# A change to a kernel

A Trainium2 kernel in Tile. Each change is traced through the code before it is run; then its result is given, and at the end why.

## The inputs

From the reference program:

~~~python
D_MODEL = 2048
BATCH = 1
SEQ = 128
DEPTH = 2
DEC_BATCH = 1
DEC_SEQ = 256
PAST_LEN = 128
GRID_W = 64
HEAD_DIM = 128
N_Q_HEADS = 8
N_KV_HEADS = 2
Q_PER_KV = N_Q_HEADS // N_KV_HEADS
ATT_WIDTH = N_Q_HEADS * HEAD_DIM
KV_WIDTH = N_KV_HEADS * HEAD_DIM
HG_HEADS = 8
HG_DK = 128
HG_DV = 128
HG_KW = HG_HEADS * HG_DK
HG_VW = HG_HEADS * HG_DV
IN_AB = ATT_WIDTH + 2 * KV_WIDTH + 3 * HG_KW + 2 * HG_VW
MIX_WIDTH = ATT_WIDTH + HG_VW
N_AB_LAYERS = (DEPTH + 1) // 2
N_C_LAYERS = DEPTH // 2
POOL_WINDOWS = (2, 4, 8, 16)
POOL_GROUP = D_MODEL // len(POOL_WINDOWS)
D_FF = 4 * D_MODEL
Q_BLOCK = 128
HG_CHUNK = 16
ROPE_THETA = 10000.0
ROPE_HALF = HEAD_DIM // 2
EPS = 1e-6
N_MOD = 6
kernel_name = "hybrid_diffusion_prefix_ctx_step"
_drawn_inputs = setup_inputs
def setup_inputs(seed: int = 0) -> dict:
    key = jax.random.key(seed)
    ks = jax.random.split(key, 24)
    f32 = jnp.float32
    nrm = lambda k, shape, s=1.0: jax.random.normal(k, shape, f32) * s
    return {
        "x_prompt": nrm(ks[0], (BATCH, SEQ, D_MODEL)),
        "x_sample": nrm(ks[1], (DEC_BATCH, DEC_SEQ, D_MODEL)),
        "cache_k": nrm(ks[2], (DEC_BATCH, N_AB_LAYERS, PAST_LEN, N_KV_HEADS, HEAD_DIM)),
        "cache_v": nrm(ks[3], (DEC_BATCH, N_AB_LAYERS, PAST_LEN, N_KV_HEADS, HEAD_DIM)),
        "state_hgrn_fwd": nrm(ks[4], (DEC_BATCH, N_AB_LAYERS, HG_HEADS, HG_DK, HG_DV), 0.5),
        "state_hgrn_bwd": nrm(ks[5], (DEC_BATCH, N_AB_LAYERS, HG_HEADS, HG_DK, HG_DV), 0.5),
        "c": nrm(ks[6], (DEC_BATCH, D_MODEL)),
        "c_ctx": nrm(ks[7], (D_MODEL,)),
        "w_ada": nrm(ks[8], (DEPTH, D_MODEL, N_MOD * D_MODEL), 0.5 * D_MODEL ** -0.5),
        "b_ada": nrm(ks[9], (DEPTH, N_MOD * D_MODEL), 0.01),
        "norm_mix": 1.0 + nrm(ks[10], (DEPTH, D_MODEL), 0.02),
        "norm_mlp": 1.0 + nrm(ks[11], (DEPTH, D_MODEL), 0.02),
        "w_in_ab": nrm(ks[12], (N_AB_LAYERS, D_MODEL, IN_AB), D_MODEL ** -0.5),
        "w_out_ab": nrm(ks[13], (N_AB_LAYERS, MIX_WIDTH, D_MODEL), MIX_WIDTH ** -0.5),
        "q_norm": 1.0 + nrm(ks[14], (N_AB_LAYERS, HEAD_DIM), 0.02),
        "k_norm": 1.0 + nrm(ks[15], (N_AB_LAYERS, HEAD_DIM), 0.02),
        "hg_norm": 1.0 + nrm(ks[16], (N_AB_LAYERS, HG_DV), 0.02),
        "lb_raw": nrm(ks[17], (2, DEPTH + 1, HG_KW), 0.5),
        "w_pool": nrm(ks[18], (N_C_LAYERS, len(POOL_WINDOWS), POOL_GROUP, POOL_GROUP), POOL_GROUP ** -0.5),
        "pool_scale": 1.0 + nrm(ks[19], (N_C_LAYERS, D_MODEL), 0.1),
        "w_mlp_in": nrm(ks[20], (DEPTH, D_MODEL, D_FF), D_MODEL ** -0.5),
        "w_mlp_out": nrm(ks[21], (DEPTH, D_FF, D_MODEL), D_FF ** -0.5),
        "final_norm": 1.0 + nrm(ks[22], (D_MODEL,), 0.02),
    }
def setup_inputs(seed=0):
    import zlib
    import numpy as np
    out = dict(_drawn_inputs(seed))
    spreads = {}
    factors = {'cache_k': 6.935,
     'cache_v': 5.714,
     'state_hgrn_fwd': 21.756,
     'state_hgrn_bwd': 21.61,
     'norm_mix': 2.977,
     'norm_mlp': 4.92,
     'q_norm': 8.0,
     'k_norm': 7.897,
     'hg_norm': 8.0,
     'final_norm': 8.057,
     'pool_scale': 7.8}
    for name, (base, spread) in spreads.items():
        noise = np.random.default_rng([zlib.crc32(name.encode()), seed]).standard_normal(out[name].shape)
        drawn = base * np.exp(spread * noise) if base else spread * noise
        out[name] = __import__('jax').numpy.asarray(drawn.astype(out[name].dtype))
    for name, factor in factors.items():
        out[name] = (out[name] * factor).astype(out[name].dtype)
    return out
~~~

## The kernel

This version passes the check below. Parts that the changes do not touch are left out, as marked.

~~~python
from contextlib import ExitStack
import numpy as np
import concourse.bass as bass
import concourse.tile as tile
from concourse import mybir
from concourse._compat import with_exitstack
F32 = mybir.dt.float32
F32R = mybir.dt.float32r
U8 = mybir.dt.uint8
AF = mybir.ActivationFunctionType
ALU = mybir.AluOpType
PSUM = bass.MemoryType.PSUM
DRAM = bass.MemoryType.DRAM
AX = mybir.AxisListType
P = 128
D = 2048
KC = D // P
T = 384
TP = 128
TS = 256
STREAMS = ((0, 0, TP), (1, TP, TS))
DFF = 8192
HEADS = 8
EPS = 1e-6
WINDOWS = (2, 4, 8, 16)
BAND = P + max(WINDOWS) // 2
ATT_SCALE = P ** -0.5
LEVELS = (1, 2, 4, 8, 16, 32, 64)
COL_Q, COL_K, COL_V = 0, 1024, 1280
COL_HQ, COL_ZF, COL_ZB, COL_HI, COL_HG = 1536, 2560, 3584, 4608, 5632
SH1, SC1, G1, SH2, SC2, G2 = range(6)
FIRST = (((0,) * 4, (1,) * 4), (1, 1, 1, 1, 0, 0, 0, 1), (0, 1, 1, 1, 0, 1, 0, 1), (0, 1, 1, 1, 0, 1, 0, 1))
SPLIT_RING = 5
AHEAD = 4
PSRD = 2.4
LEAD = 6
WARM = (4, 3, 7)
WARM_START = 8
HY1 = 4.0
HY = (3.1, 3.1, 2.5, 3.1)
ED = 2.0
# ... lines 42 to 47 stand in the diff
    ident = np.eye(P, dtype=f)
    t = np.arange(P)
    masks = np.zeros((P, 1 + len(LEVELS), P), f)
    masks[:, 0] = ident
    for n, b in enumerate(LEVELS):
        same = (t[:, None] // (2 * b)) == (t[None, :] // (2 * b))
        other = (t[:, None] // b) != (t[None, :] // b)
        masks[:, n + 1] = same & other
    half = 64
    inv = (f(10000.0) ** (-np.arange(0, half, 2, dtype=f) / f(half))).astype(f)
    tok = np.arange(TS)
    ar = (tok // 64).astype(f)[:, None] * inv
    ac = (tok % 64).astype(f)[:, None] * inv
    ang = np.concatenate([ar, ar, ac, ac], axis=-1).astype(f)
    rope = np.stack([np.cos(ang).T, np.sin(ang).T], axis=1).astype(f)
    rot = np.zeros((P, P), f)
    for m in range(P):
        if (m // 32) % 2 == 0:
            rot[m + 32, m] = -1.0
        else:
            rot[m - 32, m] = 1.0
    sel = np.zeros((P, 6 + 2 * HEADS - 1), f)
    for v in range(2):
        sel[v::32, v] = 1.0
    for j in range(4):
        sel[32 * j, 2 + j] = 1.0
    sel[:, 6 + HEADS - 1] = 1.0
    fold = np.zeros((P, 2, 32), f)
    for b in range(4):
        for v in range(2):
            for j in range(4):
                for n in range(4):
                    fold[b * 32 + v * 16 + j * 4 + n, 0, v * 16 + b * 4 + n] = 1.0
    for b in range(2):
        for v in range(2):
            for n in range(8):
                fold[b * 16 + v * 8 + n, 1, v * 16 + b * 8 + n] = 1.0
    pool = np.zeros((P, len(WINDOWS), T + BAND), f)
    for g, w in enumerate(WINDOWS):
        for off, length in ((0, TP), (TP, TS)):
            full = np.zeros((length, length), f)
            for j in range(length):
                lo = min(max(j - w // 2, 0), length)
                hi = min(max(j + w - w // 2, 0), length)
                full[lo:hi, j] = f(1.0) / f(hi - lo)
                full[j, j] -= f(1.0)
            if length == TP:
                pool[:, g, :TP] = full
            else:
                pool[:, g, TP:T] = full[:P]
                pool[:, g, T:] = full[P:, TS - BAND:]
    return {"mats": np.concatenate([ident, rot, fold.reshape(P, -1), sel], axis=1),
            "tables": np.concatenate([masks.reshape(P, -1), rope.reshape(P, -1)], axis=1), "band": pool}
def view(base, dims, extra=0):
    return bass.AP(tensor=base.tensor, offset=base.offset + extra,
                   ap=[list(base.ap[0])] + [list(d) for d in dims])
class Model:
    def __init__(self, ctx, tc, a):
        self.ctx, self.tc, self.nc, self.a = ctx, tc, tc.nc, a
# ... lines 107 to 112 stand in the diff
        self.items.append({"kind": "w", "src": src, "shape": shape, "proc": proc, "pre": pre})
    def a_unit(self, src, shape, proc):
        self.items.append({"kind": "a", "src": src, "shape": shape, "proc": proc, "pre": None, "half": {}})
    def load(self, n):
        if n >= len(self.items) or "raw" in self.items[n] or self.items[n]["kind"] == "r":
            return
        it = self.items[n]
        raw = it.get("pool", self.raw_pool).tile([P, 2048], F32, name="raw", tag="raw")
        k = it["shape"][0]
        dst = raw.rearrange("p (k c) -> p k c", k=k)
        eng = self.nc.gpsimd if it.get("queue") else self.nc.sync
        eng.dma_start(dst[:, :k // 2] if it.get("one") else dst, it["src"])
        it["raw"] = raw
    def split_hi(self, j):
        n, half = divmod(j, 2)
        if n >= len(self.items) or j <= self.done_split:
            return
        it = self.items[n]
        if it["kind"] == "w" and n < self.n_start and not (it.get("one") and half):
            if self.live == SPLIT_RING:
                return
            self.live += 1
        self.done_split = j
        if it["kind"] == "r":
            return
        self.load(n)
        if it.get("one") and half:
            return
        k, c = it["shape"]
        raw = it["raw"][:, half * 1024:(half + 1) * 1024]
        if it["kind"] == "a":
            it["half"][half] = raw.rearrange("p (k c) -> p k c", k=k // 2)
            if "pool" not in it:
                it["proc"](half, it["half"][half])
            return
        sp = self.split_pool.tile([P, 2, 1024], F32R, name="sp", tag="sp")
        self.nc.scalar.activation(sp[:, 0], raw, AF.Copy)
        self.lows.append((sp, raw))
        it.setdefault("sp", {})[half] = sp.rearrange("p s (k c) -> p s k c", k=k // 2)
    def split_lo(self):
        while self.lows:
            sp, raw = self.lows.pop(0)
            self.nc.vector.tensor_tensor(sp[:, 1], raw, sp[:, 0].bitcast(F32), op=ALU.subtract)
    def flush(self):
        while self.pend:
            self.pend.pop(0)()
    def task(self, queue, gen, delay=0.0):
        self.queues[queue].append([gen, self.now + delay])
    def later_on(self, fn):
# ... lines 162 to 164 left out
        self.task("e", gen(), ED)
    def advance(self, q):
# ... lines 167 to 169 left out
        except StopIteration:
            q.pop(0)
# ... lines 172 to 178 left out
    def drain(self, *names):
        for name in names:
            while self.queues[name]:
                self.advance(self.queues[name])
    def drain_bg(self):
        self.drain("e", "h", "q")
    def run(self):
        self.done_split = -1
        self.lows = []
        self.live = 0
        for n in (0, 1, 2, 4, 3, 5):
            self.load(n)
        last_a = max(n for n, it in enumerate(self.items) if "pool" in it) - 3
        real = [it["kind"] == "w" and not (it.get("one") and half) for it in self.items for half in range(2)]
        for j in range(2 * len(self.items)):
# ... lines 194 to 210 left out
            it = self.items[n]
            if it["kind"] == "r":
                if half == 0:
                    self.flush()
                    if it["pre"]:
                        it["pre"]()
                    self.split_lo()
                    self.tick(0.0)
                    it["proc"](0, it["of"]["sp"][0])
                    self.live -= 1
                continue
            if it["kind"] == "a" or (it.get("one") and half):
                self.split_lo()
                if "pool" in it:
                    self.flush()
                    it["proc"](half, it["half"][half])
                continue
            if half == 0 and it["pre"]:
                self.flush()
                it["pre"]()
# ... lines 231 to 233 left out
            it["proc"](half, it["sp"][half])
            self.live -= n < self.n_start and not it.get("again")
# ... lines 236 to 246 left out
    def job(self, w, r0, c0, nk, mov, evac, pre=None, tail=False):
        st = {}
        nc = self.nc
        def make(u):
            def proc(half, sp):
                if u == 0 and half == 0:
                    st["ps"] = [self.acc.tile([P, 512], F32, name="acc", tag="acc") for _ in range(2)]
                g0 = u * 8 + half * 4
                if tail and u == nk - 1 and half == 1:
# ... lines 256 to 264 left out
                    self.pend.append(lambda: evac(st["ps"], (1,)))
# ... lines 266 to 268 left out
                if u == nk - 1 and half == 1:
                    self.pend.append(lambda: evac(st["ps"]))
# ... lines 271 to 280 left out
    def acc_pair(self):
        return [self.acc.tile([P, 512], F32, name="acc", tag="acc") for _ in range(2)]
    def start_units(self, w, specs, pre=None):
        tiles = {}
        def make(q, n):
            def proc(half, sp):
# ... lines 287 to 289 left out
                if q == 3:
                    self.pend.append(lambda: specs[n][1](tiles[n]))
            return proc
        return [self.quarter(w, specs[n][0], q, make(q, n), pre) for q in range(4) for n in range(len(specs))]
    def first_units(self, w, specs):
        tiles = {}
# ... lines 296 to 306 left out
        def make(s, n):
            def proc(half, sp):
                if n < 4:
                    tiles[n] = self.acc_pair()
                elif s == 0:
                    tiles[n] = [self.ps_s.tile([P, 512], F32, name="acc", tag="s"),
                                self.ps_bg.tile([P, 512], F32, name="acc", tag="bg")]
# ... lines 314 to 316 left out
                if n < 4:
                    self.pend.append(lambda: put_aside(s, n))
                elif s == last:
                    self.pend.append(lambda: specs[n][1](tiles[n]))
# ... lines 321 to 329 left out
        for s in range(last):
            units[5 * s]["pre"] = lambda: self.drain("f")
        units[5 * last]["pre"] = self.open_mix
        return units
    def job_tok(self, w, c0, evac):
        st = {}
        nc = self.nc
        def make(u):
            def proc(half, sp):
                if u == 0 and half == 0:
                    st["ps"] = [self.acc.tile([P, 512], F32, name="acc", tag="acc") for _ in range(3)]
# ... lines 341 to 352 left out
                if u == 1 and half == 1:
                    self.pend.append(lambda: evac(st["ps"]))
            return proc
        for u in range(2):
            src = w[u * 1024:(u + 1) * 1024, c0:c0 + 256].rearrange("(k p) c -> p k c", p=P)
            self.w_unit(src, (8, 256), make(u))
    def h_mov(self, kc):
        return self.hh[:, kc], self.hl[:, kc]
    def part(self, layer, which):
        return self.mods[:, layer * 6 + which]
    def ada_done(self, layer, which, chunk0, n, ps):
        nc = self.nc
        dst = self.part(layer, which)[:, chunk0:chunk0 + n]
        b = self.b_t[:, layer * 96 + which * 16 + chunk0:layer * 96 + which * 16 + chunk0 + n]
        nc.vector.tensor_tensor(dst, ps, b.unsqueeze(2).to_broadcast([P, n, 2]), op=ALU.add)
        if which in (SC1, SC2):
            g0 = (0 if which == SC1 else 32) + layer * 16 + chunk0
            g = self.gain_t[:, g0:g0 + n].unsqueeze(2).to_broadcast([P, n, 2])
            nc.vector.scalar_tensor_tensor(dst, dst, 1.0, g, op0=ALU.add, op1=ALU.mult)
        if which == G1 and layer == 1:
            g = self.gain_t[:, 80 + chunk0:80 + chunk0 + n].unsqueeze(2).to_broadcast([P, n, 2])
            nc.vector.tensor_tensor(dst, dst, g, op=ALU.mult)
    def ada_pe(self, layer, which, block, each=None, then=None):
        nc = self.nc
        st = {}
        c0 = which * D + block * 512
        def make(u):
            def proc(half, raw):
                if u == 0 and half == 0:
                    st["ps"] = self.ps_a.tile([P, 512], F32, name="psa", tag="a")
                for k in range(2):
                    kc = u * 4 + half * 2 + k
                    j = kc % 4
                    nc.tensor.matmul(st["ps"][32 * j:32 * j + 32], self.cpad[:, kc], raw[:, k],
                                     start=(u == 0), stop=(u == 3))
                if each:
                    each(2 * u + half)
                if layer == 0 and which in (SH1, SC1):
                    self.tick(0.5)
                if u == 3 and half == 1:
                    if layer == 0 and which in (SH1, SC1):
                        self.drain("f")
                    rows = self.small.tile([P, 512], F32, name="adarow", tag="adarow")
                    nc.scalar.activation(rows, st["ps"], AF.Copy)
                    if layer == 0 and which in (SH1, SC1):
                        self.task("f", finish(rows), PSRD)
                        if block == 0:
# ... lines 400 to 411 stand in the diff
            for i in range(4):
                nc.tensor.matmul(ps[:, i], rows[:, i * P:(i + 1) * P], self.sel[:, 0:2], start=True, stop=True)
            self.ada_done(layer, which, block * 4, 4, ps)
            if then:
                then()
            yield 0.0
        for u in range(4):
            src = self.a["w_ada"][layer, u * 512:(u + 1) * 512, c0:c0 + 512].rearrange("(k p) c -> p k c", p=P)
            self.a_unit(src, (4, 512), make(u))
            if layer == 0 and which in (SH1, SC1):
                self.items[-1]["pool"] = self.ada_pool
    def ada_first(self, which, part, each, then=None):
        nc = self.nc
        st = {}
        c0 = which * D + part * 256
        def make(u):
            def proc(half, raw):
                if u == 0 and half == 0:
                    st["ps"] = self.ps_a.tile([P, 512], F32, name="psa", tag="a")
                for k in range(4):
                    kc = u * 8 + half * 4 + k
                    nc.tensor.matmul(st["ps"][32 * k:32 * k + 32, :256], self.cpad[:, kc], raw[:, k],
                                     start=(kc < 4), stop=(kc >= 12))
                each(2 * u + half)
                self.tick(0.5)
                if u == 1 and half == 1:
                    self.drain("f")
                    rows = self.small.tile([P, 512], F32, name="adarow", tag="adarow")
                    nc.scalar.activation(rows[:, :256], st["ps"][:, :256], AF.Copy)
                    self.task("f", finish(rows), PSRD)
                    if part == 0:
                        self.drain("f")
            return proc
        def finish(rows):
            ps = self.ps_bg.tile([P, 2, 2], F32, name="psr", tag="bg")
            for i in range(2):
                nc.tensor.matmul(ps[:, i], rows[:, i * P:(i + 1) * P], self.sel[:, 0:2], start=True, stop=True)
            self.ada_done(0, which, part * 2, 2, ps)
            if then:
                if part == 0:
                    self.keep_busy(WARM_START)
                then()
            yield 0.0
        for u in range(2):
            src = self.a["w_ada"][0, u * 1024:(u + 1) * 1024, c0:c0 + 256].rearrange("(k p) c -> p k c", p=P)
            self.a_unit(src, (8, 256), make(u))
            self.items[-1]["pool"] = self.ada_pool
    def ada_fold(self, layer, which, n, k, folded):
        ps = self.ps_bg.tile([P, 32], F32, name="psr", tag="bg")
        self.nc.tensor.matmul(ps, folded[:k], self.fold[:k, n], start=True, stop=True)
        self.ada_done(layer, which, 0, KC, ps.rearrange("p (v k) -> p k v", v=2))
        yield 0.0
    def ada_dve(self, layer, which, block):
        nc = self.nc
        st = {}
        c0 = which * D + block * 1024
        def make(u):
# ... lines 469 to 475 stand in the diff
                        nc.vector.tensor_scalar(st["acc"][:, v], raw[:, 0], s, None, op0=ALU.mult)
                    else:
                        nc.vector.scalar_tensor_tensor(st["acc"][:, v], raw[:, 0], s, st["acc"][:, v],
                                                       op0=ALU.mult, op1=ALU.add)
                if kc == KC - 1:
                    self.task("f", finish(), 4.0)
# ... lines 482 to 490 stand in the diff
                    nc.tensor.matmul(psr[32 * j:32 * j + 32], self.ones[:, :32],
                                     st["acc"][:, v, cb * 512:(cb + 1) * 512], start=True, stop=True)
            rows = self.small.tile([P, 512], F32, name="adarow", tag="adarow")
            nc.scalar.activation(rows, psr, AF.Copy)
            at = block * 16
            nc.gpsimd.dma_start(folded[at:at + 16], rows[0::32].rearrange("j (n c) -> j n c", n=4))
            yield 6.0
            if block == 1:
                yield from self.ada_fold(layer, which, 1, 32, folded)
        for u in range(8):
            src = self.a["w_ada"][layer, u * 256:(u + 1) * 256, c0:c0 + 1024].rearrange("(k p) c -> p k c", p=P)
            self.a_unit(src, (2, 1024), make(u))
    def setup(self):
        nc, tc, ctx, a = self.nc, self.tc, self.ctx, self.a
        pool = lambda name, **k: ctx.enter_context(tc.tile_pool(name=name, **k))
        cp = self.cp = pool("const", bufs=1)
        self.small = pool("small", bufs=1)
        self.raw_pool = pool("rawp", bufs=RAW_RING)
        self.split_pool = pool("splitp", bufs=SPLIT_RING)
        self.hpool = pool("hp", bufs=1)
        self.acc = pool("acc", bufs=4, space=PSUM)
        self.ps_bg = pool("psbg", bufs=2, space=PSUM)
        self.ps_s = pool("pss", bufs=1, space=PSUM)
        self.ps_a = pool("psa", bufs=1, space=PSUM)
        dram = pool("spill", bufs=1, space=DRAM)
        self.x_spill = dram.tile([P, 3, D], F32, name="x_spill")
        self.x_kept = [dram.tile([P, KC, T], F32, name="x_kept") for _ in range(2)]
        self.early = ctx.enter_context(ExitStack())
        self.O = self.early.enter_context(tc.tile_pool(name="early", bufs=1, side="right")).tile(
            [P, HEADS, T], F32, name="O")
        self.start_ctx = ExitStack()
        sp = self.start_ctx.enter_context(tc.tile_pool(name="start", bufs=1, side="right"))
        self.tmp = sp
        self.ada_pool = self.start_ctx.enter_context(tc.tile_pool(name="adap", bufs=4, side="right"))
        mats = cp.tile([P, 2 * P + 64 + 6 + 2 * HEADS - 1], F32, name="mats")
        nc.sync.dma_start(mats, a["mats"])
        self.ident, self.rot, self.sel = mats[:, :P], mats[:, P:2 * P], mats[:, 2 * P + 64:]
        self.fold = mats[:, 2 * P:2 * P + 64].rearrange("p (n m) -> p n m", n=2)
        self.ones = cp.tile([P, P], F32, name="ones")
        nc.gpsimd.memset(self.ones, 1.0)
        self.eps = cp.tile([P, 1], F32, name="eps")
        nc.gpsimd.memset(self.eps, EPS)
# ... lines 533 to 548 left out
        def turn(out, t):
            n = out.shape[1]
            ps = self.ps_bg.tile([P, P], F32, name="pvec", tag="bg")
            nc.tensor.transpose(ps[:, :n], t, self.ident[:n, :n])
            nc.vector.tensor_copy(out, ps[:, :n])
        line = lambda x: x.rearrange("(n p) -> n p", p=P)
# ... lines 555 to 603 left out
    def spread_x(self):
        ps = self.ps_bg.tile([P, T], F32, name="pbc", tag="bg")
        self.spread(ps, self.ss)
# ... lines 607 to 621 left out
    def turn_x(self, kc):
        nc = self.nc
        x = self.xt[:, :, kc * P:(kc + 1) * P]
        ps = self.ps_bg.tile([P, 3, P], F32, name="px", tag="bg")
# ... lines 626 to 642 left out
    def make_h(self, *args):
        for _ in self.making(*args):
            pass
    def making(self, chunks, xn, sh, sc, act=False):
        nc = self.nc
        prev = None
        for n, kc in enumerate(list(chunks) + [None]):
# ... lines 650 to 675 left out
    def square_into(self, kcs, late=False):
        nc = self.nc
        add = self.nc.vector.tensor_tensor
        for kc in kcs:
            sq = self.sqp.tile([P, T], F32, name="sq", tag="sq", bufs=3)
            nc.scalar.activation(sq, self.x[:, kc], AF.Square)
            self.sqs.append(sq)
        if kcs[0] < 2 and len(self.sqs) == 2:
            self.sqacc = self.sqp.tile([P, T], F32, name="sqacc", tag="sqacc", bufs=1)
            add(self.sqacc, self.sqs.pop(0), self.sqs.pop(0), op=ALU.add)
        while kcs[0] > 1 and len(self.sqs) > (late or kcs[-1] == KC - 1):
            add(self.sqacc, self.sqacc, self.sqs.pop(0), op=ALU.add)
    def norm(self):
# ... lines 689 to 691 left out
        for b in range(3):
            for n, t in enumerate([self.sqacc] + self.sqs):
# ... lines 694 to 701 left out
        self.spread(pb, r)
        self.keep_busy(WARM[2])
        return pb
    def keep_busy(self, n):
        if n:
            ps = self.ps_bg.tile([P, P], F32, name="busy", tag="bg")
            for _ in range(n):
                self.nc.tensor.matmul(ps, self.ident, self.ident, start=True, stop=True)
    def spread(self, out, r):
        for b in range(3):
            self.nc.tensor.matmul(out[:, b * P:(b + 1) * P], r[:, b:b + 1].to_broadcast([P, P]), self.ident,
                                  start=True, stop=True)
# ... lines 714 to 719 left out
    def norm_h(self, layer, sh, sc):
        xn = self.normed(self.norm())
        self.new_h()
        self.task("h", self.keep_x(layer), 4.0)
        making = self.making(range(KC), xn, self.part(layer, sh), self.part(layer, sc), 1)
        for n in (6, 3, 3, 2, 2, 1):
            for _ in range(n):
# ... lines 727 to 733 left out
    def hgrn_jobs(self, pair, between=None):
        nc = self.nc
        w = self.a["w_in_ab"][0]
        st = {}
        def evac_z(d):
            def go(ps):
                if d == 0:
                    st["f"] = [self.hg.tile([P, 2, T], F32, name="f", tag="f", bufs=3) for _ in range(2)]
                sig = [self.sig() for _ in range(2)]
# ... lines 743 to 751 left out
        def evac_q(ps):
            st["q"] = [self.hg.tile([P, T], F32, name="hq", tag="hq", bufs=2) for _ in range(2)]
            sig = [self.sig() for _ in range(2)]
# ... lines 755 to 760 left out
        def evac_i(ps):
            self.drain("e", "h")
# ... lines 763 to 768 left out
            for o in range(2):
                self.task("h", self.hgrn_head(2 * pair + o, o, st), 1.5)
            self.task("h", self.hgrn_norm(pair))
        c = pair * 256
        specs = [(COL_ZF + c, evac_z(0)), (COL_ZB + c, evac_z(1)), (COL_HQ + c, evac_q)]
        if pair == 0:
            first = self.first_units(w, specs + [(COL_Q + 256 * p, self.q_evac(p)) for p in range(2)])
            for part in range(2):
                keep, self.items = self.items, []
                for which in (SC1, SH1):
                    each = lambda i, part=part, o=4 * (which == SH1): self.first_work(part, i + o)
                    self.ada_first(which, part, each, (lambda part=part: self.first_h(2 * part, 2 * part + 2))
                                   if which == SH1 else None)
                now, self.items = self.items, keep
                for it, n in zip(now, FIRST[0][part]):
                    self.items += first[:n]
                    del first[:n]
                    self.items.append(it)
            self.items.append(first.pop(0))
            for b in range(1, 4):
                keep, self.items = self.items, []
                for which in (SC1, SH1):
                    each = lambda i, b=b, o=8 * (which == SH1): self.start_work(b, i + o)
                    self.ada_pe(0, which, b, each, (lambda b=b: self.first_h(4 * b, 4 * b + 4))
                                if which == SH1 else None)
                now, self.items = self.items, keep
                for it, n in zip(now, FIRST[b]):
                    self.items.append(it)
# ... lines 797 to 805 left out
    def hgrn_head(self, h, o, st):
# ... lines 807 to 814 left out
        for d, at in ((0, 0), (1, 3)):
            nc.vector.tensor_scalar(A[:, at * T:(at + 1) * T], f[:, d], -1.0, 1.0, op0=ALU.mult, op1=ALU.add)
# ... lines 817 to 828 left out
        ps = self.ps_bg.tile([P, 3, P], F32, name="pl", tag="bg")
# ... lines 830 to 833 left out
        for n, b in enumerate(LEVELS):
            pl = self.ps_bg.tile([P, 3, P], F32, name="pl", tag="bg")
# ... lines 836 to 838 left out
            for at, par in ((0, 1), (2 * T + b, 0)):
                x = view(base, [[2 * b, T // b], [1, b]], at)
# ... lines 841 to 850 left out
        ps = self.ps_bg.tile([P, 4, P], F32, name="pl", tag="bg")
# ... lines 852 to 860 left out
        po = self.ps_bg.tile([P, 3, P], F32, name="po", tag="bg")
# ... lines 862 to 869 left out
        pt = self.ps_bg.tile([P, 2, P], F32, name="pst", tag="bg")
# ... lines 871 to 880 left out
    def hgrn_norm(self, pair):
# ... lines 882 to 885 left out
        for h in (2 * pair, 2 * pair + 1):
# ... lines 887 to 889 left out
            pb = self.ps_bg.tile([P, T], F32, name="pbh", tag="bg")
# ... lines 891 to 893 left out
    def gate_jobs(self, pair):
        nc = self.nc
        def evac(ps):
            sig = [self.sig() for _ in range(2)]
# ... lines 898 to 911 left out
    def q_evac(self, p):
        nc = self.nc
        def go(ps):
            sq = [self.hg.tile([P, T], F32, name="qsq", tag="qsq", bufs=2) for _ in range(2)]
# ... lines 916 to 918 left out
            self.task("q", rest(sq), QD)
        def rest(sq):
            pr = self.ps_bg.tile([P, 2, 3, 2], F32, name="pqs", tag="bg")
# ... lines 922 to 931 left out
    def qk_evac(self, dst, gain, new_k=False):
        nc = self.nc
        def go(ps):
            for o in range(2):
                nc.scalar.activation(dst[:, o], ps[o][:, :T], AF.Copy)
            self.task("q", norm())
        def norm():
            pr = self.ps_bg.tile([P, 512], F32, name="pqs", tag="bg")
# ... lines 940 to 949 left out
            for o in range(2):
                pb = self.ps_bg.tile([P, T], F32, name="pbh", tag="bg")
# ... lines 952 to 955 left out
            if new_k:
                pk = self.ps_bg.tile([P, 2, P], F32, name="pk", tag="bg")
# ... lines 958 to 965 left out
    def rope_into(self, dst):
        nc = self.nc
        for o in range(2):
            s = dst[:, o, TP:]
            pr = self.ps_bg.tile([P, TS], F32, name="prt", tag="bg")
# ... lines 971 to 976 left out
    def att_jobs(self):
        nc, a = self.nc, self.a
        w = a["w_in_ab"][0]
        def evac_v(ps):
# ... lines 981 to 984 left out
            ps = self.ps_bg.tile([P, 2, P], F32, name="pck", tag="bg")
# ... lines 986 to 1002 left out
    def scores(self, h):
# ... lines 1004 to 1007 left out
        s1 = self.ps_bg.tile([P, 512], F32, name="s1", tag="bg")
        s2 = self.ps_bg.tile([P, 512], F32, name="s2", tag="bg")
# ... lines 1010 to 1017 left out
        for n, (s, _) in enumerate(parts):
            nc.vector.tensor_reduce(mx[:, n:n + 1], s, axis=AX.X, op=ALU.max)
        nc.vector.scalar_tensor_tensor(mx, mx, -1.0, rs, op0=ALU.mult, op1=ALU.mult)
        for n, (s, e) in enumerate(parts):
            nc.scalar.activation(e, s, AF.Exp, bias=mx[:, n:n + 1], scale=rs[:, n:n + 1], accum_out=sm[:, n:n + 1])
        nc.vector.reciprocal(sm, sm)
        for n, (_, e) in enumerate(parts):
            nc.vector.tensor_scalar(e, e, sm[:, n:n + 1], None, op0=ALU.mult)
        return p
    def turned(self, p):
        nc, wk = self.nc, self.attp
        t1 = self.ps_s.tile([P, 2, 2, P], F32, name="t1", tag="s")
        t2 = self.ps_bg.tile([P, 3, P], F32, name="t2", tag="bg")
        for a in range(2):
            for b in range(2):
                nc.tensor.transpose(t1[:, b, a], p[:, a, b * P:(b + 1) * P], self.ident)
            nc.tensor.transpose(t2[:, a], p[:, a, 2 * P:T], self.ident)
        nc.tensor.transpose(t2[:, 2], p[:, 0, T:], self.ident)
        pt = wk.tile([P, 7, P], F32, name="probt", tag="probt", bufs=1)
        nc.scalar.activation(pt[:, 0:4], t1.rearrange("p a b c -> p (a b) c"), AF.Copy)
        nc.vector.tensor_copy(pt[:, 4:7], t2)
        return pt
    def values(self, h, pt):
        nc, g = self.nc, h // 4
        v = self.V[:, :, g * P:(g + 1) * P]
        po = self.ps_s.tile([P, T], F32, name="pov", tag="s")
        nc.tensor.matmul(po[:, :P], v[:, 0], pt[:, 6], start=True, stop=True)
        for b, kb in enumerate((1, 2, 3)):
            nc.tensor.matmul(po[:, P:], v[:, kb], pt[:, 2 * b:2 * b + 2].rearrange("p a c -> p (a c)"),
                             start=(b == 0), stop=(b == 2))
        nc.scalar.activation(self.mixB[:, 0, h], po, AF.Copy)
        nc.vector.tensor_tensor(self.mixB[:, 1, h], po, self.mixB[:, 0, h].bitcast(F32), op=ALU.subtract)
    def sig(self):
        return self.mixp.tile([P, T], F32, name="sig", tag="sig", bufs=2)
    def open_mix(self):
        self.drain("f")
        self.start_ctx.close()
        self.mix_ctx = ExitStack()
        self.mixp = self.mix_ctx.enter_context(self.tc.tile_pool(name="mixp", bufs=1, side="right"))
        self.sig()
        self.rq = self.mixp.tile([P, HEADS, 3], F32, name="rq")
        self.oss = self.mixp.tile([P, HEADS, 3], F32, name="oss")
        self.ck = self.mixp.tile([P, 2, P], F32, name="ckt")
        self.V = self.mixp.tile([P, 4, 256], F32, name="V")
        self.K = self.mixp.tile([P, 2, 512], F32, name="K")
# ... lines 1063 to 1068 stand in the diff
        mf = self.hg.tile([P, 4 * T], F32, name="maskf", tag="arr")[:, :n * P]
        self.nc.gpsimd.dma_start(self.rope, self.a["tables"][:, n * P:].rearrange("p (n t) -> p n t", n=2))
        self.nc.gpsimd.dma_start(mf, self.a["tables"][:, :n * P])
        self.nc.gpsimd.tensor_copy(self.masks, mf.rearrange("p (n t) -> p n t", n=n))
    def open_x(self):
        self.drain_bg()
        self.hg_ctx.close()
        self.xctx = self.ctx.enter_context(ExitStack())
        xp = self.xctx.enter_context(self.tc.tile_pool(name="xp", bufs=1))
        self.x = xp.tile([P, KC, T], F32, name="x")
        self.sqp = xp
        self.task("q", self.read_x(), 1.0)
    def read_x(self):
        for k in range(0, KC, 4):
            for b in range(3):
                self.nc.gpsimd.dma_start(self.x[:, k:k + 4, b * P:(b + 1) * P],
                                         self.x_spill[:, b, k * P:(k + 4) * P].rearrange("p (k t) -> p k t", t=P))
            yield 3.8
    def after_in(self):
        self.drain_bg()
        self.mixA = self.hpool.tile([P, 2, HEADS, T], F32R, name="mixA", tag="hh")
        self.mixB = self.hpool.tile([P, 2, HEADS, T], F32R, name="mixB", tag="hl")
        for h in range(HEADS):
            self.split_act(self.mixA[:, 0, h], self.mixA[:, 1, h], self.O[:, h])
            if h == 2:
                gate = self.last_gate()
            if h == 3:
                gate()
        self.attp = self.mix_ctx.enter_context(self.tc.tile_pool(name="attp", bufs=1, side="right"))
        self.task("q", self.attend())
    def mix_mov(self, m):
        return lambda kc: (getattr(self, m)[:, 0, kc], getattr(self, m)[:, 1, kc])
    def out_jobs(self):
        w = self.a["w_out_ab"][0]
        for half, m in ((1, "mixA"), (0, "mixB")):
            for p in range(8):
                def evac(ps, os=(0, 1), p=p, half=half):
                    for o in os:
                        self.add_x(2 * p + o, ps[o], self.part(0, G1))
                    if half == 0:
                        self.square_into([2 * p + o for o in os])
                at = len(self.items)
                self.job(w, half * 1024, p * 256, 1, self.mix_mov(m), evac,
                         self.drain_bg if p == half == 0 else None, half == 0 and p == 7)
                if p == 0 and half:
                    self.items[at]["early"] = self.after_in
    def keep_x(self, layer):
        for k in range(0, KC, 4):
            self.nc.gpsimd.dma_start(self.x_kept[layer][:, k:k + 4], self.x[:, k:k + 4])
            yield 4.0
    def settle(self, layer):
        nc = self.nc
        old = {}
        for kc in range(-2, KC):
            if kc + 2 < KC:
                t = old[kc + 2] = self.mlpp.tile([P, T], F32, name="xold", tag="xold", bufs=3)
                nc.gpsimd.dma_start(t, self.x_kept[layer][:, kc + 2])
            if kc >= 0:
                g, t = self.part(layer, G2), old.pop(kc)
# ... lines 1128 to 1132 left out
    def open_mlp(self):
        self.mlp_ctx = ExitStack()
        self.mlpp = self.mlp_ctx.enter_context(self.tc.tile_pool(name="mlpp", bufs=1))
        self.tmp = self.mlpp
    def mlp_jobs(self, layer, first, ada=()):
        nc = self.nc
        w1, w2 = self.a["w_mlp_in"][layer], self.a["w_mlp_out"][layer]
# ... lines 1140 to 1142 left out
        def next_ada():
            if ada:
                ada.pop(0)()
        for ch in range(last + 1):
            for p in range(4):
                def evac1(ps, p=p):
                    if p == 0:
                        self.hid = self.mlpp.tile([P, 2, 8, T], F32R, name="hid", tag="hid")
                    r = [self.mlpp.tile([P, T], F32, name="relu", tag="relu", bufs=2) for _ in range(2)]
                    q = [self.mlpp.tile([P, T], F32, name="rsq", tag="rsq", bufs=2) for _ in range(2)]
# ... lines 1153 to 1157 left out
                pre = (lambda: self.task("h", self.settle(layer), 4.0)) if (ch, p) == (last, 0) else None
                c0 = ch * 1024 + p * 256
                if ch == 0 and p < 2:
                    two.append((c0, evac1))
# ... lines 1162 to 1167 left out
            for p in range(8):
                def evac2(ps, os=(0, 1), p=p, ch=ch):
                    if ch in (0, last) and p == 0:
                        self.drain("h")
                    for o in os:
# ... lines 1173 to 1177 left out
                        else:
                            self.add_x(kc, ps[o], self.part(layer, G2))
                        if ch == last and layer == 1:
                            self.task("f", self.final_chunk(kc), 1.0)
                    if ch == last and layer == 0:
# ... lines 1183 to 1189 left out
    def pool_jobs(self):
# ... lines 1191 to 1193 left out
        for g in range(4):
            st = {}
            def proc(half, sp, g=g, st=st):
                if half == 0:
                    more = [self.acc] * 3 if g % 2 == 0 else [self.acc, self.ps_a, self.ps_s]
                    tags = ["acc"] * 3 if g % 2 == 0 else ["acc", "a", "s"]
                    st["ps"] = [m.tile([P, 512], F32, name="acc", tag=t) for m, t in zip(more, tags)]
# ... lines 1201 to 1211 left out
                if half == 1:
                    y = self.poolp.tile([P, 3, 512], F32, name="ytok", tag="ytok", bufs=2)
                    for t, ps in enumerate(st["ps"]):
                        nc.scalar.activation(y[:, t], ps, AF.Copy)
                    ys.append(y)
# ... lines 1217 to 1221 left out
    def make_more(self, n):
        for _ in range(n):
            next(self.pool_h, None)
    def pool_pre(self):
        self.drain("f")
        self.mlp_ctx.close()
        self.pool_ctx = ExitStack()
        self.poolp = self.pool_ctx.enter_context(self.tc.tile_pool(name="poolp", bufs=1))
# ... lines 1230 to 1243 left out
    def pool_band(self, g, y):
        nc = self.nc
        for c in range(4):
            po = self.ps_bg.tile([P, T], F32, name="pp", tag="bg")
# ... lines 1248 to 1252 left out
            self.add_x(kc, po, self.part(1, G1))
            self.square_into([kc], True)
    def final_chunk(self, kc):
        nc = self.nc
        if kc == 0:
# ... lines 1258 to 1260 left out
            self.fss = self.mlpp.tile([P, 3, KC], F32, name="fss")
        ps = self.ps_bg.tile([P, 3, P], F32, name="pf", tag="bg")
# ... lines 1263 to 1266 left out
        junk = self.mlpp.tile([P, P], F32, name="fjunk", tag="fjunk", bufs=2)
# ... lines 1268 to 1270 left out
    def finish(self):
        nc, a = self.nc, self.a
        r = self.mlpp.tile([P, 3], F32, name="frstd")
# ... lines 1274 to 1285 left out
    def build(self):
        ctx, tc, a = self.ctx, self.tc, self.a
# ... lines 1288 to 1290 left out
        def to_mlp0():
            self.mix_ctx.close()
            self.early.close()
            self.open_mlp()
            yield from self.norm_h(0, SH2, SC2)
        def to_mlp1():
            self.drain("f")
            self.pool_ctx.close()
            self.open_mlp()
            yield from self.norm_h(1, SH2, SC2)
        self.hgrn_jobs(0)
        n0 = len(self.items)
        value, key, *queries = self.att_jobs()
        self.hgrn_jobs(1, key)
        self.hgrn_jobs(2, queries[0])
        self.hgrn_jobs(3)
        queries[1]()
        value()
        for p in range(4):
            self.gate_jobs(p)
        n1 = len(self.items)
        self.out_jobs()
        n2 = len(self.items)
        def units(go, *args):
            keep, self.items = self.items, []
            go(*args)
            made, self.items = self.items, keep
            return made
        def dve(*parts):
            return [u for layer, which in parts for b in range(2) for u in units(self.ada_dve, layer, which, b)]
        def pe(*parts):
            return [u for which in parts for b in range(4) for u in units(self.ada_pe, 0, which, b)]
        def spread(body, extra, lo, hi):
            out, done = [], 0
            for n, it in enumerate(body):
                want = min(max(n - lo, 0) * len(extra) // (hi - lo), len(extra))
                out += extra[done:want]
                done = max(done, want)
                out.append(it)
            return out + extra[done:]
        mix, self.items = self.items, []
        self.mlp_jobs(0, to_mlp0)
        mlp0, self.items = self.items, []
        self.pool_jobs()
# ... lines 1335 to 1341 stand in the diff
        self.n_start = n0
        self.run()
        self.drain("f")
        self.finish()
        self.mlp_ctx.close()
@with_exitstack
def hybrid_step_kernel(ctx: ExitStack, tc: tile.TileContext, a):
    ctx.enter_context(tc.manual_schedule())
    Model(ctx, tc, a).build()
_INS = ["x_prompt", "x_sample", "cache_k", "cache_v", "state_hgrn_fwd", "state_hgrn_bwd", "c", "c_ctx", "w_ada",
        "b_ada", "norm_mix", "norm_mlp", "w_in_ab", "w_out_ab", "q_norm", "k_norm", "hg_norm", "lb_raw", "w_pool",
        "pool_scale", "w_mlp_in", "w_mlp_out", "final_norm"]
_OUTS = [("out_yp", (1, 128, 2048)), ("out_ys", (1, 256, 2048)), ("out_k", (1, 1, 128, 2, 128)),
         ("out_v", (1, 1, 128, 2, 128)), ("out_sf", (1, 1, 8, 128, 128)), ("out_sb", (1, 1, 8, 128, 128))]
# ... lines 1356 to 1362 stand in the diff
    for n, v in given.items():
        arrays[f"in_{n}"] = v
        a[n] = nc.dram_tensor(f"in_{n}", v.shape, mybir.dt.from_np(v.dtype), kind="ExternalInput").ap()
    for n, shape in _OUTS:
        a[n] = nc.dram_tensor(n, shape, F32, kind="ExternalOutput").ap()
    a["out_s"] = (a["out_sf"], a["out_sb"])
    with tile.TileContext(nc) as tc:
        hybrid_step_kernel(tc, a)
    r = _run(nc, [arrays], core_ids=[0])
    return tuple(r.results[0][n] for n, _ in _OUTS)
~~~

## The check

Each version is built for the chip and then run in the instruction-level simulator with its race detector on. The run must end, and the outputs must be finite and agree with the reference within bounds. A version can fail by a data race, a semaphore race, a deadlock, NaN or inf, wrong values, a read of memory that it has not written, or a refusal by the build. The simulator fills memory that was never written with NaN and refuses most reads of bytes that still belong to an earlier tile. Tile gives a tile its slot at its first write; tiles of one tag take their slots in the order in which the code first writes them, while other ready work may be reordered; a deadlock over slots is found when the kernel is built.

## Change 1, to the kernel above

~~~diff
--- before.py
+++ after.py
@@ -42,6 +42,7 @@
 QD = 2.5
 SPILL = 10
 RAW_RING = 3
+QUIET = (0, 9, 10, 20, 20, 28, 36, 37, 37, 38, 38, 49, 50, 51, 52, 53)
 DMA_AHEAD = 6
 def _const_arrays():
     f = np.float32
@@ -107,6 +108,7 @@
         self.items = []
         self.pend = []
         self.sqs = []
+        self.folded = {}
         self.queues = {"e": [], "h": [], "q": [], "f": []}
         self.now = 0.0
     def w_unit(self, src, shape, proc, pre=None):
@@ -400,12 +402,13 @@
                             self.drain("f")
                     else:
                         if block == 0:
-                            self.folded = self.small.tile([P, P], F32, name="folded", tag="folded", bufs=2)
+                            self.folded[layer, which] = self.small.tile([P, P], F32, name="folded", tag="folded", bufs=3)
+                        folded = self.folded[layer, which]
                         for v in range(2):
                             at = block * 32 + v * 16
-                            nc.gpsimd.dma_start(self.folded[at:at + 16], rows[v::32].rearrange("j (n c) -> j n c", n=4))
+                            nc.gpsimd.dma_start(folded[at:at + 16], rows[v::32].rearrange("j (n c) -> j n c", n=4))
                         if block == 3:
-                            self.task("f", self.ada_fold(layer, which, 0, P, self.folded), 6.5)
+                            self.task("f", self.ada_fold(layer, which, 0, P, folded), 6.5)
             return proc
         def finish(rows):
             ps = self.ps_bg.tile([P, 4, 2], F32, name="psr", tag="bg")
@@ -469,7 +472,7 @@
             def proc(half, raw):
                 kc = u * 2 + half
                 if kc == 0:
-                    st["acc"] = self.mlpp.tile([P, 2, 1024], F32, name="adaacc", tag="adaacc")
+                    st["acc"] = self.accp.tile([P, 2, 1024], F32, name="adaacc", tag="adaacc")
                 for v in range(2):
                     s = self.cpad[:, kc, v:v + 1]
                     if kc == 0:
@@ -482,9 +485,9 @@
             return proc
         def finish():
             if block == 0:
-                self.folded = self.small.tile([P, P], F32, name="folded", tag="folded", bufs=2)
-            folded = self.folded
-            psr = self.ps_a.tile([P, 512], F32, name="psa", tag="a")
+                self.folded[layer, which] = self.small.tile([P, P], F32, name="folded", tag="folded", bufs=3)
+            folded = self.folded[layer, which]
+            psr = self.ps_bg.tile([P, 512], F32, name="psa", tag="bg")
             for v in range(2):
                 for cb in range(2):
                     j = 2 * v + cb
@@ -1063,6 +1066,7 @@
         self.Q = self.mixp.tile([P, HEADS, T], F32, name="Q")
         self.nc.gpsimd.dma_start(self.ck, self.a["cache_k"][0, 0])
         self.nc.gpsimd.dma_start(self.V[:, 3], self.a["cache_v"][0, 0].rearrange("t h d -> t (h d)"))
+        self.accp = self.ctx.enter_context(self.tc.tile_pool(name="accp", bufs=1))
         self.hg_ctx = ExitStack()
         self.hg = self.hg_ctx.enter_context(self.tc.tile_pool(name="hgp", bufs=1))
         n = 1 + len(LEVELS)
@@ -1335,7 +1339,18 @@
         pool, self.items = self.items, []
         self.mlp_jobs(1, to_mlp1)
         mlp1 = self.items
-        self.items = mix[:n0] + spread(mix[n0:], pe(G1, SH2, SC2), 0, len(mix) - n0 - 3)
+        body, quiet = mix[n0:], dve((0, SH2))
+        steps = len(body) - 3
+        own = pe(G1, SC2)
+        out, done = [], 0
+        for n, it in enumerate(body):
+            want = min(n * len(own) // steps, len(own))
+            out += own[done:want]
+            done = want
+            out.append(it)
+            for _ in range(QUIET.count(n)):
+                out.append(quiet.pop(0))
+        self.items = mix[:n0] + out + own[done:] + quiet
         self.items += spread(mlp0, dve((0, G2), *[(1, which) for which in range(5)]), 9, len(mlp0) - 26)
         self.items += pool
         self.items += spread(mlp1, dve((1, G2)), 9, len(mlp1) - 40)
@@ -1356,7 +1371,7 @@
 def kernel(**inputs):
     import concourse.bacc as _bacc
     from concourse.bass_utils import run_bass_kernel_spmd as _run
-    nc = _bacc.Bacc("TRN2", target_bir_lowering=False, num_devices=1)
+    nc = _bacc.Bacc("TRN2", target_bir_lowering=False, num_devices=1, dynamic_dma_scratch_size=8192)
     arrays, a = {}, {}
     given = {n: np.ascontiguousarray(inputs[n]) for n in _INS}
     given.update(_const_arrays())
~~~

### Trace

1. The hunks, in order.
 - `QUIET`: a tuple of positions in the mix body.
 - `self.folded = {}`: a dict replaces the single attribute.
 - `ada_pe`: `folded` is keyed by `(layer, which)`; the tag has 3 slots instead of 2, each [128,128] fp32, 512 B per partition.
 - `ada_dve` unit: `adaacc` ([P,2,1024] fp32, 8192 B) comes from `accp` instead of `mlpp`.
 - `ada_dve` finish: dict `folded`; `psr` moves from `ps_a` (one bank) to `ps_bg` tag "bg" (two banks).
 - `open_mix`: `accp` is opened on `ctx`, bufs=1, just before `hg_ctx`.
 - `build`: layer 0's SH2 goes from `pe` to `dve`, and its units are placed by `QUIET`.
 - `kernel`: `dynamic_dma_scratch_size=8192`.

2. Count of quiet units. `dve((0, SH2))` gives 2 blocks of 8 units, 16 in all. `QUIET` holds 0, 9, 10, 20, 20, 28, 36, 37, 37, 38, 38, 49, 50, 51, 52, 53: also 16. So `quiet.pop(0)` never meets an empty list. Body length, if each 256-column job over 2048 rows is two units: pairs 1 to 3 give 24, key 2, queries 4, value 2, gates 8, out jobs 16, in total 56. `steps` is then 53 and position 53 exists. A shorter body would only append the remainder through `+ quiet`.

3. Does `accp` exist before the first quiet unit? `open_mix` is the `pre` of a unit among the first pair's, inside `mix[:n0]`. Quiet unit 0 follows body item 0. Lookahead processes `a` units early, by about `AHEAD = 4` halves, and the first group still has the evac_i job and further starting units behind `open_mix` in the plan of `hgrn_jobs(0)`; the exact tail is left out. `ada_pe` units of the body face no such condition, but the first quiet unit comes only after body item 0, a further two halves on. The distance looks sufficient.

4. Stack order of the pools. `accp` is opened on the default side before `hg_ctx`. Later `hg_ctx.close()`, `xctx` and `mlp_ctx` open and close above it; `mix_ctx`, `start_ctx` and `early` are on the right. Nothing beneath `accp` closes before it.

5. Space. In the mix phase `accp` adds 8192 B and `folded` 512 B. The Trainium skill's SBUF page puts the descriptor scratch at 16 KiB per partition, so 8192 returns 8192 B. Net growth is 512 B in the mix and pool phases; in an mlp phase the old `adaacc` leaves `mlpp`, so the net is 8192 − 8192 − 8192 + 512, a reduction. The full mix total cannot be formed, since `hg` tiles are left out. Growth of 512 B is small.

6. Is half the descriptor scratch enough? Among the GpSimd DMAs printed: `x_kept` writes have 128 rows of 6 KiB, `tables` 128 rows, `folded` 16 short runs, `read_x` 128 × 4 runs of 512 B. The debugging page of the Trainium skill names too many descriptors for the carveout as a hang cause, with no per-DMA number for 8 KiB. None of these is element-strided, so the counts are a few hundred over 16 engines. A residual doubt remains about the builder's own limit.

7. PSUM in finish. Could `psr` in "bg" collide with an open group? In the mix phase `ada_pe` keeps `st["ps"]` in `ps_a` over four units; a finish in `ps_a` could ask for the one bank while it is open. "bg" avoids that. `psr` gets four matmuls, each `start=True, stop=True`, at partitions 0, 32, 64, 96, 512 columns, all quadrants, then one ScalarE read of fully written data. Distinct quadrants mean no flag clears another's bits. There is no yield between the `psr` writes and the read, so the bank's release needs no later task. `ada_fold` already used "bg" from the "f" queue in this phase.

8. `folded` slots. Keys in the mix: G1, SC2, SH2. G1's block 0 comes first. SC2's first block finishes at own unit 20, near n = 34; SH2's first finish follows position 37. Three tiles, three slots. Layer 0's G2 takes G1's slot, long after G1's fold. Would one generator write another's tile? The key and the local `folded` bind per part, which the single attribute would not have done. DVE rows: block 0 writes 0:16, block 1 writes 16:32, and the fold reads `folded[:32]`, all written.

9. `adarow` has one slot shared by both paths. Each user that fills `folded` writes `rows` and issues its reading DMA at once, with no yield between, so the next ScalarE write waits only on issued DMAs.

10. `adaacc` has one slot, and positions 37, 37 put block 0's unit 7 directly before block 1's unit 0. Unit 7 queues `finish()` with delay 4.0; unit 8 then writes a new `adaacc` before the finish matmuls appear in code. Is that a cycle? The new write needs the old tile released, hence finish's four matmuls. Those need the first accumulator (complete at kc = 15), `ones`, and a "bg" bank whose earlier users precede them in code. Weights consumed until then were loaded before unit 8's raw, or take one of the other two of `RAW_RING = 3`. A finish delayed past several weight units would jam the raw ring, but 4.0 is short beside the 6.0 and 6.5 waits used elsewhere. Other DVE work such as `split_lo` may go ahead of the waiting write. If it could not, PE work needing later DVE results ahead of finish would close a cycle; the tick lines are left out. This stays the chief risk, and no printed line makes the cycle certain.

11. Is SH2 ready for `norm_h(0, SH2, SC2)`? The last unit is after item 53, executed early through `split_hi`. Finish waits 4.0, yields 6.0, then folds: about 10 units of time against items 52 to 55, four 1 MiB weight units, plus `norm()`. SC2's fold, ahead in "f", waits 6.5 from slightly earlier. `to_mlp0` shows no `drain("f")`; the lines around `norm_h`'s loop are left out. The same reliance held for SC2, with a shorter delay. Lateness would give an unwritten read of `mods`; the margin appears adequate.

12. DVE operands: `raw[:, 0]`, the `cpad` scalar and `adaacc` are fp32 SBUF starting at partition 0, so VectorE's quadrant hazard does not arise. `fold` index 1 maps b*16+v*8+n, matching `j = 2 * v + cb` rows of four.

13. Weighing: no certain fault was found. The riskiest access is block 1's first `adaacc` write against block 0's pending finish; it is relieved because finish depends only on earlier work once `psr` is in "bg". Next come the SH2 fold's timing and the mix space. The forecast is a pass, with a slot deadlock as the main alternative.

Verdict before the run: it passes the check (chance of passing: 73 in 100).

### Result

The version deadlocked.

~~~text
DeadlockException: Deadlock detected!
Tile adaacc_5222 (needed by I-5223, InstTensorScalarPtr from kernel.py::479) is waiting for a slot of tag 'adaacc' (without tag= or offset=, a tile's tag is its name) of pool 'accp' (bufs=1); all of that tag's slots are held by adaacc_1561.
Tile raw_5340 (needed by I-5341, InstDMACopy from kernel.py::126) is waiting for a slot of tag 'raw' (without tag= or offset=, a tile's tag is its name) of pool 'rawp' (bufs=3); all of that tag's slots are held by raw_5132, raw_5216, raw_5338.
If the tiles on a line above must be live at the same time, raise bufs= for their tag or give some of them another tag.
  line 1384, in kernel: with tile.TileContext(nc) as tc:
~~~

## Trying a fix

Step 10 found it: adaacc_5222 is block 1's accumulator at the adjacent positions 37, 37, and adaacc_1561 is block 0's, still unread by the queued `finish()`. A repair can emit those matmuls before the next first write, wherever `QUIET` or `spread` places the units.

~~~diff
--- before.py
+++ after.py
@@ -110,4 +110,5 @@
         self.sqs = []
         self.folded = {}
+        self.acc_held = False
         self.queues = {"e": [], "h": [], "q": [], "f": []}
         self.now = 0.0
@@ -473,4 +474,7 @@
                 kc = u * 2 + half
                 if kc == 0:
+                    while self.acc_held:
+                        self.advance(self.queues["f"])
+                    self.acc_held = True
                     st["acc"] = self.accp.tile([P, 2, 1024], F32, name="adaacc", tag="adaacc")
                 for v in range(2):
@@ -494,4 +498,5 @@
                     nc.tensor.matmul(psr[32 * j:32 * j + 32], self.ones[:, :32],
                                      st["acc"][:, v, cb * 512:(cb + 1) * 512], start=True, stop=True)
+            self.acc_held = False
             rows = self.small.tile([P, 512], F32, name="adarow", tag="adarow")
             nc.scalar.activation(rows, psr, AF.Copy)
~~~

The loop advances queue "f" only until the four matmuls of the pending `finish()` stand in the code, so the one slot of `adaacc` can be freed by earlier instructions; no space is added. The forced finish takes a "bg" bank at a new point, where two suspended generators might hold both. The SH2 fold may still come too late for `norm_h`, which the deadlock would have hidden. Both look less likely than a pass. Chance of passing: 77 in 100.

The patched version passed the check.

The run confirms the cause: with the flag loop before the first write, the version passes; it was not run on a chip. The patch cures the fault and keeps the placement by `QUIET`. It gives up the delay of 4.0 for `finish` wherever the next block begins sooner, and may force tasks ahead of it in "f" too. The loop does not stop right at the four matmuls: the step that clears the flag runs on to `yield 6.0`, so the copy into `rows` and the DMA into `folded` are emitted there as well. The forecast's worries, both "bg" banks held and a late SH2 fold, did not show.

## Why change 1 failed

The deciding rule is Tile's: a slot is freed only after all accessors of its tile, and the new tile's first write waits for that. Under `tc.manual_schedule()` VectorE work likely stays in code order, so `split_lo`'s subtractions queue behind the blocked write. Matmuls that need VectorE results queued behind that write then likely stand on TensorE ahead of `finish`'s own, which closes the cycle. The `raw` line of the message is likely a consequence, since blocked work never releases those slots.

Before the change `adaacc` had one slot too, but its units were only spread through the MLP bodies. Body units between two blocks likely let the ticks run `finish` first.

On a chip. The build stops while the instructions are being ordered, so no program exists and nothing reaches a chip.

The trace in hindsight. Step 10 went wrong. It found the pair, the pending `finish` and the single slot, and kept the pair as its chief risk, but played it down with "Other DVE work such as `split_lo` may go ahead of the waiting write" and "4.0 is short". Neither was checked. The printed `tc.manual_schedule()` likely rules overtaking out. By the Trainium skill's page "TensorE: Matmul & The Clock Gate", VectorE's queue is strict FIFO, so work issued behind a blocked write cannot pass it. That the build issues this work in code order is inferred here from `tc.manual_schedule()`.

The delay counts only if something runs the "f" queue between the two units. At n = 37 the own count rises from 21 to 22 before body item 37, then both quiet units follow with nothing between. `split_hi` calls their `proc` directly, and no printed line there advances "f". Lines 194 to 210 of `run` and the tick lines are left out, so that `finish` was still unemitted is read from the message and from the patched run.

Step 13's relief, that `finish` "depends only on earlier work", fails as well: matmuls emitted ahead of those of `finish` likely wait for VectorE work queued behind the blocked write.

The counts of step 2 hold: 16 entries and, under its stated condition on units per job, 56 body units and `steps` 53. Step 11's doubt about a late SH2 fold and step 6's about the scratch size did not come true: the patched version keeps `QUIET` and the 8192 bytes, and it passes.

To carry over. When a tile's last reader sits in a delayed task and a change moves the units that write tiles of its tag, check that this reader is emitted in code before the first write that needs its slot, or that nothing the reader needs waits behind that write. Under a manual schedule, do not assume that other work on that engine can overtake the blocked write.
